# A change to a kernel

A Trainium2 kernel in raw Bass. Each change is traced through the code before it is run; then its result is given, and at the end why.

## The inputs

From the reference program:

~~~python
D_MODEL = 2048
BATCH = 1
SEQ = 256
DEPTH = 1
GRID_W = 64
CTX_LEN = 256
HA = 8
DK_A = 128
DV_A = 128
WK_A = HA * DK_A
WA = HA * DV_A
CHUNK_A = 64
POOL_WINDOWS = (2, 4, 8, 16)
N_POOL = 4
POOL_GW = 256
WB = N_POOL * POOL_GW
HQ = 8
HKV = 2
GQ = HQ // HKV
HD = 128
WC = HQ * HD
WINDOW = 128
BLOCK_Q = 128
ROPE_THETA = 10000.0
N_BRANCH = 3
BRANCH_W = 1024
D_FF = 4 * D_MODEL
N_ADA = 6
LN_EPS = 1e-5
RMS_EPS = 1e-6
ALPHA = (2.0 * DEPTH) ** 0.25
BETA = (8.0 * DEPTH) ** -0.25
COL_AQ = 0
COL_AI = COL_AQ + WK_A
COL_AG = COL_AI + WA
COL_AFF = COL_AG + WA
COL_AFB = COL_AFF + WK_A
COL_B = COL_AFB + WK_A
COL_CQ = COL_B + WB
COL_CK = COL_CQ + WC
COL_CV = COL_CK + HKV * HD
COL_GATE = COL_CV + HKV * HD
N_COLS = COL_GATE + N_BRANCH * D_MODEL
kernel_name = 'hybrid_dit_hgrn2_pool_swa_trunk'
_drawn_inputs = setup_inputs
def setup_inputs(seed: int = 0) -> dict:
    key = jax.random.key(seed)
    ks = jax.random.split(key, 20)
    def nrm(k, shape, s):
        return jax.random.normal(k, shape, jnp.float32) * s
    return {
        'x': nrm(ks[0], (BATCH, SEQ, D_MODEL), 1.0),
        'c': nrm(ks[1], (BATCH, D_MODEL), 1.0),
        'ctx': nrm(ks[2], (BATCH, CTX_LEN, D_MODEL), 1.0),
        'c_ctx': nrm(ks[3], (D_MODEL,), 1.0),
        'w_ada': nrm(ks[4], (DEPTH, D_MODEL, N_ADA * D_MODEL), 0.3 * D_MODEL ** -0.5),
        'b_ada': nrm(ks[5], (DEPTH, N_ADA * D_MODEL), 0.02),
        'w_in': nrm(ks[6], (DEPTH, D_MODEL, N_COLS), D_MODEL ** -0.5),
        'hgrn_lb': nrm(ks[7], (DEPTH, 2, WK_A), 0.1),
        'hgrn_norm': 1.0 + nrm(ks[8], (DEPTH, WA), 0.1),
        'pool_w': nrm(ks[9], (DEPTH, N_POOL, POOL_GW, POOL_GW), POOL_GW ** -0.5),
        'pool_scale': 1.0 + nrm(ks[10], (DEPTH, WB), 0.1),
        'attn_sink': nrm(ks[11], (DEPTH, HQ), 0.5),
        'w_branch': nrm(ks[12], (DEPTH, N_BRANCH, BRANCH_W, D_MODEL), BRANCH_W ** -0.5),
        'w_out': nrm(ks[13], (DEPTH, D_MODEL, D_MODEL), BETA * D_MODEL ** -0.5),
        'ln1_g': 1.0 + nrm(ks[14], (DEPTH, D_MODEL), 0.1),
        'ln1_b': nrm(ks[15], (DEPTH, D_MODEL), 0.02),
        'w_ff1': nrm(ks[16], (DEPTH, D_MODEL, D_FF), D_MODEL ** -0.5),
        'w_ff2': nrm(ks[17], (DEPTH, D_FF, D_MODEL), BETA * D_FF ** -0.5),
        'ln2_g': 1.0 + nrm(ks[18], (DEPTH, D_MODEL), 0.1),
        'ln2_b': nrm(ks[19], (DEPTH, D_MODEL), 0.02),
    }
def setup_inputs(seed=0):
    import zlib
    import numpy as np
    out = dict(_drawn_inputs(seed))
    spreads = {}
    factors = {'ctx': 8.0,
     'c_ctx': 8.0,
     'b_ada': 3.76,
     'hgrn_norm': 23.758,
     'pool_scale': 8.0,
     'attn_sink': 8.0,
     'ln1_b': 2.745,
     'ln2_b': 2.931}
    for name, (base, spread) in spreads.items():
        noise = np.random.default_rng([zlib.crc32(name.encode()), seed]).standard_normal(out[name].shape)
        drawn = base * np.exp(spread * noise) if base else spread * noise
        out[name] = jnp.asarray(drawn.astype(out[name].dtype))
    for name, factor in factors.items():
        out[name] = (out[name] * factor).astype(out[name].dtype)
    return out
~~~

## The kernel

This version passes the check below. Parts that the changes do not touch are left out, as marked.

~~~python
from contextlib import ExitStack
import numpy as np
import concourse.bass as bass
from concourse import mybir
F32 = mybir.dt.float32
F32R = mybir.dt.float32r
U8 = mybir.dt.uint8
ALU = mybir.AluOpType
ACT = mybir.ActivationFunctionType
AX = mybir.AxisListType.X
P = 128
D = 2048
T = 256
C = 256
# ... lines 15 to 17 left out
HEADS = 8
HD = 128
# ... lines 20 to 22 left out
RMS_EPS = 1e-6
SCALE = HD ** -0.5
# ... lines 25 to 27 left out
RAW = 4
EXTRA = 4
PAN_AQ, PAN_AI, PAN_AG, PAN_AF, PAN_B, PAN_CQ, PAN_CKV, PAN_GATE = 0, 2, 4, 6, 10, 12, 14, 15
V_C, V_CC, V_BADA, V_NORM, V_PSC, V_L1G, V_L1B, V_SINK, NV = (
    0, 16, 32, 128, 136, 144, 160, 176, 184)
# ... lines 33 to 39 stand in the diff
        self.count = {"s": 0, "p": 0, "a": 0}
        self.split_order = []
        self.ring = RAW + EXTRA
        self.slots, self.uses, self.holder = [], [], []
    def add(self, kind, name, n, src, index):
        self.place[name, n] = at = len(self.order)
        slot = at % self.ring
        before = [m for m in range(at) if self.slots[m] == slot]
# ... lines 48 to 64 left out
def stream():
# ... lines 66 to 100 left out
    for j, branch in enumerate(BRANCHES):
        for pp in range(4):
            for q in range(4):
                panel("gates", 24 * j + 6 * pp, q, "w_in", 4 * (PAN_GATE + 4 * branch + pp) + q)
                if j and q in (0, 2):
                    summed()
            for q in range(2):
                panel("gates", 24 * j + 6 * pp + 4, q, "w_br", 8 * branch + 2 * pp + q)
# ... lines 109 to 119 left out
class Panels:
    def __init__(self):
        self.used = self.blocks = 0
        self.emptied = {"A": 0, "V": 0}
        self.bank = {}
        self.last, self.base, self.before, self.own = {}, {}, {}, {}
# ... lines 126 to 135 left out
        self.before[name, first] = [self.bank.get(b) for b in banks]
# ... lines 137 to 140 left out
def panels():
    pn = Panels()
    four = (0, 1, 2, 3)
    for first in (0, 4, 8):
        pn.add("vals", first, 4, four, "A")
    for it in range(4):
        pn.add("forget", 4 * it, 4, four, "A")
    pn.add("query", 0, 4, four, "A")
# ... lines 149 to 152 left out
    for j in range(3):
        for pp in range(4):
            pn.add("gates", 24 * j + 6 * pp, 4, (0, 1), "A")
            pn.add("gates", 24 * j + 6 * pp + 4, 2, (2, 3), "V")
# ... lines 157 to 165 left out
def build(nc, vecs, cst, rcnt, masks, xT, xtok, rows, w_ada, w_in, pool_w, w_br, w_out, w_f1, w_f2, outT):
    weights_of = {"w_ada": w_ada, "w_in": w_in, "w_br": w_br, "w_out": w_out, "w_f1": w_f1, "w_f2": w_f2}
    with ExitStack() as ctx:
        KB = 1024
# ... lines 170 to 172 left out
        def at(name, shape, off, dt=F32):
            return nc.alloc_sbuf_tensor_at(name, shape, dt, offset=base + int(off))
# ... lines 175 to 177 left out
        wlo = at("wlo", [P, 4, 2, PW], 48 * KB, F32R)
        hCL = at("hCL", [P, KT, 2, C + T], 64 * KB, F32R)
        hC, hL = hCL[:, :, :, 0:C], hCL[:, :, :, C:]
        def ctx_half(name, first, n):
            whole = at(name, [P, n, C + T], 64 * KB + first * 2 * KB)
# ... lines 183 to 190 stand in the diff
        g1b = ctx_half("g1b", 16, 8)
        res = at("res", [P, 2, D], 64 * KB)
        acc = at("acc", [P, 2, D], 80 * KB)
        g2b = at("g2b", [P, D], 96 * KB)
        lng = at("lng", [P, D], 112 * KB)
        lnb = at("lnb", [P, D], 120 * KB)
        xin = at("xin", [P, KT, 2, T], 128 * KB)
        lfk = at("lfk", [P, 2 * HEADS, T], 128 * KB)
        lf = at("lf", [P, 2 * HEADS, T], 144 * KB)
        m_t = at("m_t", [P, 2, D], 128 * KB)
        yR = [at("yR0", [P, HEADS, 2, T], 144 * KB, F32R), at("yR1", [P, HEADS, 2, T], 168 * KB, F32R)]
        h2 = at("h2", [P, KT, 2, T], 128 * KB, F32R)
        vl = at("vl", [P, 2, HEADS * HD], 160 * KB)
        vc = at("vc", [P, 2, HEADS * HD], 168 * KB)
        lv = [at("lv0", [P, 2, 4, T], 168 * KB), at("lv1", [P, 2, 4, T], 200 * KB)]
        st = at("st", [P, 2 * HEADS, HD], 176 * KB)
        sR = at("sR", [P, KT, 32], 176 * KB)
        ak = at("ak", [P, 2, C + T], 184 * KB)
# ... lines 209 to 218 left out
        zLs = [at("zL0", [P, C + T], 208 * KB), at("zL1", [P, C + T], 212 * KB)]
        zm = at("zm", [P, C + T], 214 * KB)
        pT = at("pT", [P, 2, 4, T], 192 * KB)
        qr = at("qr", [P, 4, T], 192 * KB)
        qs = at("qs", [P, 4, T], 162 * KB)
# ... lines 224 to 232 stand in the diff
        vg = at("vg", [P, 2, PW], 208 * KB)
        sg_st = at("sg_st", [P, 2, PW], 212 * KB)
        avg = at("avg", [P, 4, HD], 208 * KB)
        asum = at("asum", [P, PW], 210 * KB)
        sg = at("sg", [P, 2, PW], 212 * KB)
# ... lines 238 to 242 left out
        cs = at("cs", [P, NK], 216 * KB)
        vv = at("vv", [P, NV], 216 * KB + 3616)
# ... lines 245 to 249 left out
        col = at("col", [P, 2, 8], 216 * KB + 6080)
        ones = at("ones", [P, P], 222 * KB)
        main = ctx.enter_context(nc.psum_tensor("main", [P, 4, 512], F32))
        side = ctx.enter_context(nc.psum_tensor("side", [P, 4, 512], F32))
        ADA_PS = 448
        def sem(name):
            return ctx.enter_context(nc.semaphore(name))
# ... lines 257 to 261 left out
        freed = {"A": sem("freed_by_act"), "V": sem("freed_by_dve")}
        (vec_in, mods_in, cst_in, mask_in, pool_ld, ax_ld, g1_ld, ln_ld, g2_ld, stored, silu_sig, silu_in, silu_hi, am_out, am_used,
         h_tmp, h_hi, h_lo, z_log, z_arg, key_in, key_tr, key_cp, st_ps, st_cp, asum_ps, bc_used, lv_arg,
         lv_exp, lv_op, lv_sc, lv_cp, vg_in, o_exp, o_op, o_ps, o_sq, o_ms, o_rs, y_done, gs_sig, at_sw, at_rot,
         at_v, at_sc, at_max, at_exp, at_norm, at_tr, at_cp, at_o, at_y, y_hi, y_lo, pool_diff, pool_ps, pool_y, m_done,
         m_tr, m_hi, m_lo, ax_in, var_in, rs_out, nm_out, h2_tr, h2_hi, h2_lo, x1_done, hid_lo, y_out, cleared) = (
            sem(x) for x in (
            "vec_in mods_in cst_in mask_in pool_ld ax_ld g1_ld ln_ld g2_ld stored silu_sig silu_in silu_hi am_out am_used "
            "h_tmp h_hi h_lo z_log z_arg key_in key_tr key_cp st_ps st_cp asum_ps bc_used lv_arg "
            "lv_exp lv_op lv_sc lv_cp vg_in o_exp o_op o_ps o_sq o_ms o_rs y_done gs_sig at_sw at_rot "
            "at_v at_sc at_max at_exp at_norm at_tr at_cp at_o at_y y_hi y_lo pool_diff pool_ps pool_y m_done "
# ... lines 273 to 278 left out
        def keys_of(unit):
            return slice(384, 512) if unit % 2 == 0 else slice(256, 384)
# ... lines 281 to 314 left out
        def _(act):
            A = nc.scalar.activation
            drain = nc.scalar.drain
            def split(name, n, halves=(0, 1)):
                slot = ST.slot(name, n)
                act.wait_ge(raw_full[slot], ST.full(name, n))
                for h in halves:
# ... lines 322 to 325 left out
                    nc.scalar.copy(whi[:, q % 4], slots[slot][:, 2 * h:2 * h + 2]).then_inc(hi_made, 1)
            def split_after(name, n):
                if ST.following(name, n):
                    split(*ST.following(name, n))
            def blk(name, first, b):
                act.wait_ge(blk_done, PN.base[name, first] + b + 1)
            act.dma_start(vv[:], vecs).then_inc(vec_in, 16)
            act.dma_start(cs[:], cst).then_inc(cst_in, 16)
            act.wait_ge(vec_in, 16)
            A(sm[:].rearrange("p v k -> p (v k)"), vv[:, V_C:V_C + 2 * KT], ACT.Sigmoid).then_inc(silu_sig, 1)
            act.wait_ge(silu_in, 1)
            act.wait_ge(cleared, 1)
            nc.scalar.copy(sR[:, :, 0:2], sm[:].rearrange("p v k -> p k v")).then_inc(silu_hi, 1)
            def sums_out(n):
# ... lines 340 to 342 left out
                nc.scalar.copy(am[:, n % 2], side[:, 1 + n % 2]).then_inc(am_out, 1)
            def modulated(kc):
                for kt in range(4 * kc, 4 * kc + 4):
                    act.wait_ge(h_tmp, kt + 1)
                    nc.scalar.copy(hCL[:, kt, 0], ht[:, kt % 2].rearrange("p v t -> p (v t)")).then_inc(h_hi, 1)
# ... lines 348 to 359 left out
            for n in range(3, 12):
                split_after("vals", n)
                if n % 4 == 3:
                    t = n // 4
                    for b in range(4):
# ... lines 365 to 371 left out
                        nc.scalar.copy(dst, main[:, b]).then_inc(freed["A"], 1)
            def key_copy(it):
                act.wait_ge(key_tr, it + 1)
                nc.scalar.copy(kcT[:], side[:, 0:2].rearrange("p a b -> p (a b)")).then_inc(key_cp, 1)
            def state_copy(it):
                act.wait_ge(st_ps, it + 1)
                nc.scalar.copy(st[:, 4 * it:4 * it + 4].rearrange("p a b -> p (a b)"), side[:, 2]).then_inc(st_cp, 1)
            def gate_log(it, b):
# ... lines 380 to 385 left out
                A(L[:], L[:], ACT.Ln, bias=1.0).then_inc(z_log, 1)
            def gate_keys(it, b):
                act.wait_ge(z_arg, it * 4 + b + 1)
                A(kctx[:, b], zLs[b % 2][:, 0:C], ACT.Exp).then_inc(key_in, 1)
            act.wait_ge(cleared, 2)
            nc.scalar.preload_act_table_set("natural_log_exp_and_others")
            for it in range(4):
                for k in range(4):
                    split_after("forget", 4 * it + k)
# ... lines 395 to 405 left out
                for b in range(4):
                    blk("forget", 4 * it, b)
                    nc.scalar.copy(z4[:, b], main[:, b]).then_inc(freed["A"], 1)
            for k in range(8):
                split_after("query", k)
# ... lines 411 to 418 left out
                if k == 3:
                    for b in range(4):
                        blk("query", 0, b)
                        nc.scalar.copy(q_t[:, b], main[:, b, 0:T]).then_inc(freed["A"], 1)
# ... lines 423 to 426 left out
            def inverse_rms(i):
                nc.scalar.preload_act_table_set("natural_log_exp_and_others")
                act.wait_ge(o_ms, i + 1)
                A(o_r[i], side[:, 0:2].rearrange("p a (c b) -> p (a c) b", b=T), ACT.Ln, scale=4.0 / HD,
                  bias=4.0 * RMS_EPS)
                drain()
                A(o_r[i], o_r[i], ACT.Exp, scale=-0.5).then_inc(o_rs, 1)
                nc.scalar.preload_act_table_set("exp_and_others")
            def swap(h):
                g4 = cq[:, 4 * h:4 * h + 4]
                drain()
                nc.scalar.copy(qs[0:64], g4[64:128])
                nc.scalar.copy(qs[64:128], g4[0:64])
                nc.scalar.copy(ks[0:64, 0], ak[64:128, h, C:])
                nc.scalar.copy(ks[64:128, 0], ak[0:64, h, C:]).then_inc(at_sw, 1)
            nc.scalar.preload_act_table_set("exp_and_others")
            for i in range(2):
                for k in range(12):
                    split_after("mix", 12 * i + k)
                    if i and k == 0:
                        inverse_rms(0)
                    if k < 9:
                        act.wait_ge(lv_arg, i * 9 + k + 1)
                        t = lv[k % 2][:].rearrange("p a e t -> p (a e t)")
                        A(t, t, ACT.Exp).then_inc(lv_exp, 1)
                    if k == 10:
                        act.wait_ge(lv_sc, i * 9 + 9)
                        A(lv[0][:, 0], lf[:, 4 * i:4 * i + 4], ACT.Exp)
                        A(lv[0][:, 1], lf[:, 4 * i + 8:4 * i + 12], ACT.Exp).then_inc(o_exp, 1)
                    if k == 11:
                        act.wait_ge(o_ps, i + 1)
                        A(o_s[i], side[:, 2:4].rearrange("p a (c b) -> p (a c) b", b=T), ACT.Square).then_inc(o_sq, 1)
                    if k == 3:
                        for b in range(4):
                            blk("mix", 12 * i, b)
                            A(ya[:, i * 4 + b], main[:, b, 0:T], ACT.Tanh, scale=0.5).then_inc(gs_sig, 1)
                    if k == 7:
                        for b in range(4):
                            blk("mix", 12 * i + 4, b)
                            nc.scalar.copy(cq[:, i * 4 + b], main[:, b, 0:T]).then_inc(freed["A"], 1)
# ... lines 467 to 474 stand in the diff
                    blk("gates", first, t)
                    A(sg[:, t], main[:, t], ACT.Tanh, scale=0.5).then_inc(freed["A"], 1)
# ... lines 477 to 531 stand in the diff
                act.wait_ge(m_tr, pp + 1)
                src = side[:, 2 * (pp % 2):2 * (pp % 2) + 2].rearrange("p a (c b) -> p (a c) b", b=T)
                nc.scalar.mul(mR[:, 4 * pp:4 * pp + 4, 0], src, 0.5).then_inc(m_hi, 1)
            for pp in range(4):
                for k in range(6):
                    split_after("gates", 48 + 6 * pp + k)
                    if k == 3:
                        gate_out(2, pp)
# ... lines 540 to 545 left out
            for n in range(15):
                split_after("out", n)
                if n == 0:
                    act.wait_ge(blk_done, PN.base["gates", 70] + 2)
# ... lines 550 to 552 left out
            def inverse_std(n, t):
                act.wait_ge(var_in, 2 * n + t + 1)
                A(rs[:, t:t + 1], mv[:, t, 1:2], ACT.Ln, bias=LN_EPS)
                drain()
                A(rs[:, t:t + 1], rs[:, t:t + 1], ACT.Exp, scale=-0.5).then_inc(rs_out, 1)
# ... lines 558 to 561 left out
            for q in range(4):
                A(res[:, 0, cols(q)], res[:, 0, cols(q)], ACT.Identity, scale=rs[:, 0:1],
                  bias=nm[:, 0:1]).then_inc(n_done[0], 1)
# ... lines 565 to 567 left out
            def h2_high(q):
# ... lines 569 to 571 left out
                src = side[:, 2 * (q % 2):2 * (q % 2) + 2].rearrange("p a (c b) -> p (a c) b", b=T)
                def affine(out, n):
                    k = 4 * q + n
                    return A(out, src[:, n], ACT.Identity, scale=mods2[:, KT + k:KT + k + 1],
                             bias=mods2[:, k:k + 1])
# ... lines 577 to 584 left out
            split_after("mlp", 0)
            h2_high(2)
            split_after("mlp", 1)
            h2_high(3)
            for f in range(4):
                for n in range(32):
                    if f or n >= 2:
                        split_after("mlp", 32 * f + n)
# ... lines 593 to 605 left out
        def _(pool):
# ... lines 607 to 609 left out
            TT = nc.gpsimd.tensor_tensor
            drain = nc.gpsimd.drain
            def two_parts(out, src, count):
                one = ones[:, 0:1].unsqueeze(2) if len(src.shape) == 3 else ones[:, 0:1]
                one = one.to_broadcast(list(src.shape))
                TT(out[0], src, one, ALU.mult)
# ... lines 616 to 653 left out
            def rotate(h):
                cos, sin = cs[:, K_COS:K_COS + T], cs[:, K_SIN:K_SIN + T]
                cos4 = cos.unsqueeze(1).to_broadcast([P, 4, T])
                sin4 = sin.unsqueeze(1).to_broadcast([P, 4, T])
                pool.wait_ge(at_sw, h + 1)
                if h:
                    pool.wait_ge(at_sc, 8)
                TT(qr[:], cq[:, 4 * h:4 * h + 4], cos4, ALU.mult)
                TT(qs[:], qs[:], sin4, ALU.mult)
                TT(ks[:, 1], ak[:, h, C:], cos, ALU.mult)
                TT(ks[:, 0], ks[:, 0], sin, ALU.mult)
                drain()
                TT(qr[:], qr[:], qs[:], ALU.add)
                TT(ak[:, h, C:], ks[:, 0], ks[:, 1], ALU.add).then_inc(at_rot, 1)
            def group_values(h):
                nc.gpsimd.tensor_copy(avg[:], av[:, :, HD * h:HD * (h + 1)]).then_inc(at_v, 1)
# ... lines 670 to 680 stand in the diff
                    pool.wait_ge(freed["V"], PN.own["gates", 24 * j + 6 * pp + 4] + t + 1)
                    rows_m = m_t[:, t, cols(pp)].rearrange("p (a b) -> p a b", b=C)
                    TT(rows_m, rows_m, gz[:, 2 * t:2 * t + 2], ALU.add).then_inc(m_done, 1)
            pool.wait_ge(pool_ld, 32)
            nc.gpsimd.memset(pin[:], 0.0)
            for n in range(4):
                x2 = xb[:, 2 * n:2 * n + 2]
                drain()
                nc.gpsimd.tensor_copy(pin[:, :, 8:8 + T], x2)
                src, lo, hi = pin, 0, 272
                for step in range(n + 1):
# ... lines 692 to 696 left out
                    TT(win[step % 2][:, :, lo:hi], src[:, :, lo - left:hi - left], src[:, :, lo + right:hi + right],
                       ALU.add)
                    src = win[step % 2]
                drain()
                d2 = pd[:, 2 * n:2 * n + 2]
                TT(d2, src[:, :, 8:8 + T], rc_sb[:, n:n + 1].to_broadcast([P, 2, T]), ALU.mult)
                drain()
# ... lines 704 to 712 stand in the diff
                    for b in range(4):
                        drain()
                        pool.wait_ge(freed["V"], PN.own["mlp", first] + b + 1)
                        TT(sq[:, b], sq[:, b], sq[:, b], ALU.mult)
                        drain()
# ... lines 718 to 721 left out
        def _(dve):
            TT, TS, STT = nc.vector.tensor_tensor, nc.vector.tensor_scalar, nc.vector.scalar_tensor_tensor
# ... lines 724 to 731 left out
            def split_after(name, n):
                if ST.following(name, n):
                    split(*ST.following(name, n))
            def blk(name, first, b):
                dve.wait_ge(blk_done, PN.base[name, first] + b + 1)
            def ada_sum(n):
# ... lines 738 to 741 left out
                for j in range(CK):
                    s = sm[:, 0, k * CK + j:k * CK + j + 1]
                    if k == 0 and j == 0:
                        last = TS(asum[:], slots[slot][:, j], s, None, ALU.mult)
                    else:
                        drain()
                        last = STT(asum[:], slots[slot][:, j], s, asum[:], ALU.mult, ALU.add)
                last.then_inc(ada_used, 1)
            def gate1_out(n):
                dve.wait_ge(g1_ld, 16)
                dve.wait_ge(asum_ps, 9 + n)
                TT(in_rows(g1b, n), in_rows(g1b, n), as_rows(side[:, 2]), ALU.add).then_inc(bc_used, 1)
            def gate2_out(n):
                dve.wait_ge(g2_ld, 16)
                dve.wait_ge(asum_ps, 13 + n)
                TT(g2b[:, cols(n)], g2b[:, cols(n)], side[:, 2], ALU.add).then_inc(bc_used, 1)
            nc.vector.memset(ones[:], 1.0)
            dve.wait_ge(silu_sig, 1)
            TT(sm[:].rearrange("p v k -> p (v k)"), sm[:].rearrange("p v k -> p (v k)"), vv[:, V_C:V_C + 2 * KT],
               ALU.mult).then_inc(silu_in, 1)
            def mods_out(kc):
                sh, sc = slice(4 * kc, 4 * kc + 4), slice(KT + 4 * kc, KT + 4 * kc + 4)
                dve.wait_ge(am_used, 2 * kc + 2)
                TT(mods1[:, sh], side[:, 0, 8 * kc:8 * kc + 8].rearrange("p (c v) -> p c v", v=2),
                   vv[:, V_BADA + 4 * kc:V_BADA + 4 * kc + 4].unsqueeze(2).to_broadcast([P, 4, 2]), ALU.add)
                STT(mods1[:, sc], side[:, 0, 32 + 8 * kc:40 + 8 * kc].rearrange("p (c v) -> p c v", v=2), 1.0,
                    vv[:, V_BADA + KT + 4 * kc:V_BADA + KT + 4 * kc + 4].unsqueeze(2).to_broadcast([P, 4, 2]),
                    ALU.add, ALU.add)
                drain()
            def modulate(kc):
# ... lines 772 to 776 left out
                for k in range(4 * kc, 4 * kc + 4):
                    if k >= 2:
                        drain()
                    TS(ht[:, k % 2, 0], xin[:, k, 0], mods1[:, KT + k, 1:2], mods1[:, k, 1:2], ALU.mult, ALU.add)
                    TS(ht[:, k % 2, 1], xin[:, k, 1], mods1[:, KT + k, 0:1], mods1[:, k, 0:1],
                       ALU.mult, ALU.add).then_inc(h_tmp, 1)
# ... lines 783 to 826 left out
            for it in range(4):
                for k in range(4):
                    split_after("forget", 4 * it + k)
# ... lines 830 to 833 left out
            for k in range(8):
                split_after("query", k)
# ... lines 836 to 840 left out
            def level_operands(i, k):
                t = lv[k % 2]
                dve.wait_ge(lv_exp, i * 9 + k + 1)
                if LEVELS[k]:
                    TT(t[:, 0], t[:, 0], q_t[:, 4 * i:4 * i + 4], ALU.mult).then_inc(lv_op, 1)
                else:
                    TT(t[:, 1], t[:, 0], t[:, 1], ALU.add).then_inc(lv_op, 1)
            def level_scores(i, k):
# ... lines 849 to 851 left out
                for tile in range(2):
                    src = side[:, 2 * (k % 2) + tile].rearrange("p (e t) -> p e t", e=4)
# ... lines 854 to 860 left out
            def outputs(i):
                dve.wait_ge(o_rs, i + 1)
                TT(o_r[i], o_r[i], side[:, 2:4].rearrange("p a (c b) -> p (a c) b", b=T), ALU.mult)
                drain()
                for e in range(4):
                    last = STT(ya[:, i * 4 + e], o_r[i][:, e], vv[:, i * 4 + (V_NORM + e):i * 4 + (V_NORM + e + 1)],
                               ya[:, i * 4 + e], ALU.mult, ALU.mult)
                last.then_inc(y_done, 1)
            for i in range(2):
                for k in range(12):
                    if 1 <= k < 10:
                        level_operands(i, k - 1)
                    split_after("mix", 12 * i + k)
                    if i == k == 0:
                        dve.wait_ge(asum_ps, 8)
                        dve.wait_ge(cleared, 2)
                        TT(mods2[:], side[:, 3, ADA_PS:ADA_PS + 2 * KT], vv[:, V_BADA + 48:V_BADA + 80],
# ... lines 878 to 882 left out
                    if k == 10:
                        dve.wait_ge(o_exp, i + 1)
                        q4 = q_t[:, 4 * i:4 * i + 4]
                        TT(lv[0][:, 0], lv[0][:, 0], q4, ALU.mult)
                        TT(lv[0][:, 1], lv[0][:, 1], q4, ALU.mult).then_inc(o_op, 1)
                    if k == 3:
                        for b in range(4):
                            blk("mix", 12 * i, b)
                            dve.wait_ge(gs_sig, i * 4 + b + 1)
                            STT(ya[:, i * 4 + b], ya[:, i * 4 + b], 1.0, main[:, b, 0:T], ALU.add,
                                ALU.mult).then_inc(freed["V"], 1)
                    if k == 11:
                        for b in range(4):
                            blk("mix", 12 * i + 8, b)
                            nc.vector.tensor_copy(xb[:, i * 4 + b], main[:, b, 0:T]).then_inc(freed["V"], 1)
            l1g, l1b = vv[:, V_L1G:V_L1G + KT], vv[:, V_L1B:V_L1B + KT]
            sh2, sc2 = mods2[:, 0:KT], mods2[:, KT:2 * KT]
            drain()
            STT(shift[:], sc2, 1.0, l1b, ALU.add, ALU.mult)
            drain()
            TT(sh2, sh2, shift[:], ALU.add)
# ... lines 904 to 910 stand in the diff
                for t in range(2):
                    dve.wait_ge(freed["A"], PN.own["gates", first - 4] + t + 1)
                    blk("gates", first, t)
                    if j == 0:
                        STT(m_t[:, t, cols(pp)], sg[:, t], 1.0, main[:, 2 + t], ALU.add,
                            ALU.mult).then_inc(freed["V"], 1)
                    else:
                        n = 8 * (j - 1) + 2 * pp + t
                        if n >= 2:
# ... lines 920 to 970 stand in the diff
                STT(mR[:, 4 * pp:4 * pp + 4, 1], src, 0.5, mR[:, 4 * pp:4 * pp + 4, 0].bitcast(F32),
                    ALU.mult, ALU.subtract).then_inc(m_lo, 1)
            for pp in range(4):
                for k in range(6):
                    split_after("gates", 48 + 6 * pp + k)
                    if pp == 0 and k == 1:
                        branch_low(2)
# ... lines 978 to 982 left out
                    if k == 4 and pp % 2:
                        gate1_out(2 + pp // 2)
                    if k == 5:
                        branch_out(2, pp)
            def out_rows(i, t):
                blk("out", 4 * i, t)
                out = res[:, t, cols(i)]
                TT(out.rearrange("p (a b) -> p a b", b=C), as_rows(main[:, 2 * (i % 2) + t]), in_rows(g1b, i),
                   ALU.mult).then_inc(freed["V"], 1)
# ... lines 992 to 998 left out
            for n in range(15):
                split_after("out", n)
# ... lines 1001 to 1006 left out
            def second_rows(q):
                TS(res[:, 1, cols(q)], res[:, 1, cols(q)], mv[:, 1, 0:1], rs[:, 1:2],
                   ALU.subtract, ALU.mult).then_inc(n_done[1], 1)
            out_rows(3, 0)
            dve.wait_ge(rs_out, 1)
            TS(nm[:, 0:1], mv[:, 0, 0:1], -1.0, rs[:, 0:1], ALU.mult, ALU.mult).then_inc(nm_out, 1)
# ... lines 1013 to 1018 left out
            def h2_low(q):
                src = side[:, 2 * (q % 2):2 * (q % 2) + 2].rearrange("p a (c b) -> p (a c) b", b=T)
                dve.wait_ge(h2_hi, 2 * q + 1)
                drain()
                for n in range(2):
                    k = 4 * q + n
                    TS(h4[:, q % 2, n], src[:, n], mods2[:, KT + k:KT + k + 1], mods2[:, k:k + 1], ALU.mult, ALU.add)
# ... lines 1026 to 1039 left out
            def ff_out(f, i, t):
# ... lines 1041 to 1046 left out
                else:
                    out = res[:, t, cols(i)]
                    TT(out, src, g2b[:, cols(i)], ALU.mult).then_inc(freed["V"], 1)
# ... lines 1050 to 1056 left out
            def last_rows(t):
                dve.wait_ge(rs_out, 3 + t)
                for q in range(4):
# ... lines 1060 to 1063 left out
                    STT(out, out, rs[:, t:t + 1], lnb[:, cols(q)], ALU.mult, ALU.add).then_inc(y_out, 1)
# ... lines 1065 to 1111 left out
        def _(pe):
            mm = nc.tensor.matmul
# ... lines 1114 to 1240 left out
            def ada_spread(n):
                pe.wait_ge(ada_used, n * 4 + 4)
                if n > 8:
                    pe.wait_ge(bc_used, n - 8)
                mm(side[:, 2], ones[:], asum[:], start=True, stop=True).then_inc(asum_ps, 1)
# ... lines 1246 to 1289 left out
            def states(it):
                pe.wait_ge(key_cp, it + 1)
                for b in range(4):
                    for tile in range(2):
                        last = mm(side[:, 2, HD * b:HD * (b + 1)], kcT[:, C * b + P * tile:C * b + P * (tile + 1)],
# ... lines 1295 to 1317 left out
            def level(i, k):
# ... lines 1319 to 1324 left out
                elif i:
                    pe.wait_ge(y_done, i)
                elif k:
                    pe.wait_ge(mods_in, 1)
                for tile in range(2):
                    other = 1 - tile if h == 128 else tile
                    for e in range(4):
                        q = lv[k % 2][:, 0, e] if h else q_t[:, 4 * i + e]
                        last = mm(side[:, 2 * (k % 2) + tile, P * e:P * (e + 1)], lv[k % 2][:, 1, e, P * tile:P * (tile + 1)],
                                  q[:, P * other:P * (other + 1)], start=True, stop=True)
                last.then_inc(lv_sc, 1)
            def outputs(i):
# ... lines 1337 to 1339 left out
                for e in range(4):
                    out = side[:, 2 + e // 2, T * (e % 2):T * (e % 2 + 1)]
                    own = slice(HD * e, HD * (e + 1))
                    mm(out, vg[:, 0, own], pT[:, 0, e], start=True, stop=False)
                    mm(out, vg[:, 1, own], pT[:, 1, e], start=False, stop=False)
                    mm(out, sg_st[:, 0, own], lv[0][:, 0, e], start=False, stop=False)
                    last = mm(out, sg_st[:, 1, own], lv[0][:, 1, e], start=False, stop=True)
                last.then_inc(o_ps, 1)
            for i in range(2):
                def beside(k):
# ... lines 1350 to 1353 left out
                    if k == 11:
                        pe.wait_ge(o_sq, i + 1)
                        for n in range(2):
                            last = mm(side[:, n], ones[:], o_s[i][:, 2 * n:2 * n + 2], start=True, stop=True)
                        last.then_inc(o_ms, 1)
                for n in range(3):
                    features("mix", 12 * i + 4 * n, hCL, C, C + T, between=lambda k, n=n: beside(4 * n + k))
            def branch(j, pp, between):
                first = 24 * j + 6 * pp
# ... lines 1363 to 1410 stand in the diff
                for n in range(2):
# ... lines 1412 to 1417 stand in the diff
                    pe.wait_ge(m_lo, pp - 1)
# ... lines 1419 to 1425 stand in the diff
                        last = nc.tensor.transpose(out, m_t[:, t, PW * pp + P * f:PW * pp + P * (f + 1)],
                                                   cs[:, K_ID:K_ID + P])
                last.then_inc(m_tr, 1)
            for pp in range(4):
                def beside_last(k):
# ... lines 1431 to 1437 stand in the diff
                branch(2, pp, beside_last)
            for i in range(4):
                tokens("out", 4 * i, 4, 2 * (i % 2), mR, ready=lambda k: pe.wait_ge(m_lo, k + 1),
                       between=lambda k: merged(3) if i == 0 and k == 0 else None, apart=2 if i == 3 else 0)
            def normalized(q, t):
# ... lines 1443 to 1445 left out
                for f in range(4):
                    out = side[:, 2 * (q % 2) + f // 2, T * (f % 2) + P * t:T * (f % 2) + P * (t + 1)]
                    last = nc.tensor.transpose(out, res[:, t, PW * q + P * f:PW * q + P * (f + 1)],
                                               cs[:, K_ID:K_ID + P])
# ... lines 1450 to 1455 left out
            for f in range(4):
# ... lines 1457 to 1463 left out
                for i in range(4):
                    tokens("mlp", 32 * f + 16 + 4 * i, 4, 2 * (i % 2), hid,
                           ready=lambda k: pe.wait_ge(hid_lo, 16 * f + 4 * k + 4),
                           between=lambda k: ada_spread(12 + f) if i == 0 and k == 0 else None,
                           apart=2 if f == i == 3 else 0)
def constants():
    cst = np.zeros((P, NK), np.float32)
    cst[:, K_ID:K_ID + P] = np.eye(P)
    q, k = np.arange(P)[:, None], np.arange(P)[None, :]
    cst[:, K_TRI:K_TRI + P] = np.where(k <= q, 0.0, NEG)
    cst[:, K_TRI + P:K_TRI + 2 * P] = np.where(k >= q, 0.0, NEG)
# ... lines 1475 to 1495 left out
def kernel(**inputs):
# ... lines 1497 to 1500 left out
    vecs = np.concatenate([columns(a["c"][0]), columns(a["c_ctx"]), columns(a["b_ada"][0]),
                           columns(a["hgrn_norm"][0]), columns(a["pool_scale"][0]), columns(a["ln1_g"][0]),
                           columns(a["ln1_b"][0]),
                           np.broadcast_to(a["attn_sink"][0], (P, HEADS))], axis=1)
# ... lines 1505 to 1527 left out
~~~

## The check

Each version is built for the chip and then run in the instruction-level simulator with its race detector on. The run must end, and the outputs must be finite and agree with the reference within bounds. A version can fail by a data race, a semaphore race, a deadlock, NaN or inf, wrong values, a read of memory that it has not written, or a refusal by the build. The simulator fills memory that was never written with NaN and refuses most reads of bytes that still belong to an earlier tile.

## Change 1, to the kernel above

~~~diff
--- before.py
+++ after.py
@@ -33,7 +33,8 @@
 K_ID, K_TRI, K_COS, K_SIN, K_SEL, NK = 0, 128, 384, 640, 896, 898
 R_BG1, R_BG2, R_L1G, R_L1B, R_L2G, R_L2B = range(6)
 SUMS = (12, 13, 14, 15, 16, 17, 18, 19, 8, 9, 10, 11, 20, 21, 22, 23)
-BRANCHES = (0, 2, 1)
+BRANCHES = (0, 1, 2)
+ATTEND = 2
 class Stream:
     def __init__(self):
         self.order, self.place, self.nth = [], {}, {}
@@ -183,8 +184,8 @@
             return whole[:, :, 0:C]
         q_t = ctx_half("q_t", 0, HEADS)
         ya = ctx_half("ya", 8, HEADS)
-        cq = ctx_half("cq", 16, HEADS)
-        xb = ctx_half("xb", 24, HEADS)
+        cq = ctx_half("cq", 24, HEADS)
+        xb = ctx_half("xb", 16, HEADS)
         pw_sb = ctx_half("pw_sb", 0, 8)
         rc_sb = ctx_half("rc_sb", 8, 4)
         gz = ctx_half("gz", 12, 4)
@@ -224,9 +225,9 @@
         pr = at("pr", [P, 2, C + T], 196 * KB)
         prT = at("prT", [P, 2, 4, T], 200 * KB)
         ks = at("ks", [P, 2, T], 160 * KB)
-        pin = at("pin", [P, 2, 272], 160 * KB)
-        win = [at("win0", [P, 2, 272], 160 * KB + 2304), at("win1", [P, 2, 272], 160 * KB + 4608)]
-        pd = at("pd", [P, HEADS, T], 200 * KB)
+        pin = at("pin", [P, 2, 272], 168 * KB)
+        win = [at("win0", [P, 2, 272], 168 * KB + 2304), at("win1", [P, 2, 272], 168 * KB + 4608)]
+        pd = at("pd", [P, HEADS, T], 176 * KB)
         ax = at("ax", [P, 2, D], 192 * KB)
         o_s = [cq[:, 4:8], lv[1][:, 0]]
         o_r = [xb[:, 4:8], lv[1][:, 1]]
@@ -467,8 +468,8 @@
             act.wait_ge(vg_in, 2)
             swap(0)
             def branch_high(j):
-                act.wait_ge(*((y_done, 2), (at_y, 8), (pool_y, 8))[j])
-                nc.scalar.copy(yR[j % 2][:, :, 0], (ya, cq, xb)[j]).then_inc(y_hi, 1)
+                act.wait_ge(*((y_done, 2), (pool_y, 8), (at_y, 8))[j])
+                nc.scalar.copy(yR[j % 2][:, :, 0], (ya, xb, cq)[j]).then_inc(y_hi, 1)
             def gate_out(j, pp):
                 first = 24 * j + 6 * pp
                 for t in range(2):
@@ -477,55 +478,50 @@
             def attended(h, e):
                 act.wait_ge(at_o, h * 4 + e + 1)
                 nc.scalar.copy(cq[:, h * 4 + e], side[:, 3, 0:T]).then_inc(at_y, 1)
-            for h in range(2):
-                for k in range(12):
-                    split_after("gates", 12 * h + k)
-                    if h == 0 and k == 0:
+            def attend(h, k):
+                u, odd = divmod(k - ATTEND - 2, 2)
+                if not odd and 0 <= u < 8:
+                    act.wait_ge(at_max, h * 8 + u + 1)
+                    c = col[:, u % 2]
+                    A(pr[:, u % 2], side[:, u % 2], ACT.Exp, bias=c[:, 2:3], scale=SCALE, accum_out=c[:, 3:4])
+                    sink = h * 4 + (V_SINK + u // 2)
+                    A(c[:, 4:5], vv[:, sink:sink + 1], ACT.Exp, bias=c[:, 2:3]).then_inc(at_exp, 1)
+                u, odd = divmod(k - ATTEND - 4, 2)
+                if not odd and 0 <= u < 8:
+                    act.wait_ge(at_tr, h * 8 + u + 1)
+                    nc.scalar.copy(prT[:, (u // 2) % 2, :, (u % 2) * P:(u % 2 + 1) * P],
+                                   side[:, 2].rearrange("p (a b) -> p a b", a=4)).then_inc(at_cp, 1)
+                e, rest = divmod(k - ATTEND - 8, 4)
+                if not rest and 0 <= e < 4:
+                    attended(h, e)
+            def pools_out():
+                for b in range(8):
+                    act.wait_ge(pool_ps, b // 2 * 2 + 2 if b < 6 else b + 1)
+                    A(xb[:, b], side[:, (b % 7) // 2, (b % 7) % 2 * T:(b % 7) % 2 * T + T], ACT.Identity,
+                      scale=vv[:, V_PSC + b:V_PSC + b + 1]).then_inc(pool_y, 1)
+                branch_high(1)
+            for j in range(2):
+                for k in range(24):
+                    split_after("gates", 24 * j + k)
+                    if j == k == 0:
                         inverse_rms(1)
-                    if h == 0 and k == 1:
+                    if j == 0 and k == 1:
                         branch_high(0)
-                    if h == 0 and k == 5:
+                    if j == 0 and k == 5:
                         act.wait_ge(y_lo, 1)
                         act.dma_start(pw_sb, pool_w).then_inc(pool_ld, 16)
                         act.dma_start(rc_sb, rcnt).then_inc(pool_ld, 16)
-                    if h == 0 and k == 8:
+                    if j == 0 and k == 8:
                         act.wait_ge(at_rot, 1)
                         swap(1)
-                    if h and k == 0:
-                        attended(0, 3)
-                    if k in (6, 8, 10):
-                        attended(h, (k - 6) // 2)
-                    u = k - 4
-                    if 0 <= u < 8:
-                        act.wait_ge(at_tr, h * 8 + u + 1)
-                        nc.scalar.copy(prT[:, (u // 2) % 2, :, (u % 2) * P:(u % 2 + 1) * P],
-                                       side[:, 2].rearrange("p (a b) -> p a b", a=4)).then_inc(at_cp, 1)
-                    u = k - 2
-                    if 0 <= u < 8:
-                        act.wait_ge(at_max, h * 8 + u + 1)
-                        c = col[:, u % 2]
-                        A(pr[:, u % 2], side[:, u % 2], ACT.Exp, bias=c[:, 2:3], scale=SCALE,
-                          accum_out=c[:, 3:4])
-                        sink = h * 4 + (V_SINK + u // 2)
-                        A(c[:, 4:5], vv[:, sink:sink + 1], ACT.Exp, bias=c[:, 2:3]).then_inc(at_exp, 1)
-                    if k in (3, 9):
-                        gate_out(0, 2 * h + k // 6)
-            for pp in range(4):
-                for k in range(6):
-                    split_after("gates", 24 + 6 * pp + k)
-                    if pp == k == 0:
-                        attended(1, 3)
-                    if k == 3:
-                        gate_out(1, pp)
-                    if pp == 0 and k == 0:
-                        branch_high(1)
-                    if pp == 0 and k == 2:
+                    if j and k == 2:
                         act.wait_ge(y_lo, 2)
                         act.dma_start(g1b, spread(R_BG1).rearrange("p (a b) -> p a b", b=C)).then_inc(g1_ld, 16)
-            for b in range(8):
-                act.wait_ge(pool_ps, b // 2 * 2 + 2 if b < 6 else b + 1)
-                A(xb[:, b], side[:, (b % 7) // 2, (b % 7) % 2 * T:(b % 7) % 2 * T + T], ACT.Identity,
-                  scale=vv[:, V_PSC + b:V_PSC + b + 1]).then_inc(pool_y, 1)
+                    attend(j, k)
+                    if k % 6 == 3:
+                        gate_out(j, k // 6)
+                if j == 0:
+                    pools_out()
             branch_high(2)
             act.dma_start(ax[:], xtok).then_inc(ax_ld, 16)
             def merged_hi(pp):
@@ -670,11 +666,6 @@
             rotate(0)
             pool.wait_ge(o_ps, 2)
             group_values(0)
-            rotate(1)
-            pool.wait_ge(at_o, 4)
-            group_values(1)
-            pool.wait_ge(at_o, 8)
-            drain()
             def merge(j, pp):
                 for t in range(2):
                     drain()
@@ -704,9 +695,12 @@
                 last = TT(d2, d2, x2, ALU.subtract)
                 if n == 3:
                     last.then_inc(pool_diff, 1)
-                merge(1, n)
-            for pp in range(4):
-                merge(2, pp)
+            rotate(1)
+            pool.wait_ge(at_o, 4)
+            group_values(1)
+            for j in range(1, 3):
+                for pp in range(4):
+                    merge(j, pp)
             for f in range(4):
                 for i in range(4):
                     first = 32 * f + 4 * i
@@ -904,7 +898,7 @@
             STT(sc2, sc2, 1.0, l1g, ALU.add, ALU.mult)
             def branch_low(j):
                 dve.wait_ge(y_hi, j + 1)
-                TT(yR[j % 2][:, :, 1], (ya, cq, xb)[j], yR[j % 2][:, :, 0].bitcast(F32),
+                TT(yR[j % 2][:, :, 1], (ya, xb, cq)[j], yR[j % 2][:, :, 0].bitcast(F32),
                    ALU.subtract).then_inc(y_lo, 1)
             def branch_out(j, pp):
                 first = 24 * j + 6 * pp + 4
@@ -920,51 +914,46 @@
                             dve.wait_ge(m_done, n - 1)
                         STT(gz[:, 2 * t:2 * t + 2], as_rows(sg[:, t]), 1.0, as_rows(main[:, 2 + t]),
                             ALU.add, ALU.mult).then_inc(freed["V"], 1)
-            for h in range(2):
-                for k in range(12):
-                    split_after("gates", 12 * h + k)
-                    if h == 0 and k == 0:
+            def attend(h, k):
+                u, odd = divmod(k - ATTEND - 3, 2)
+                if not odd and 0 <= u < 8:
+                    c = col[:, u % 2]
+                    drain()
+                    dve.wait_ge(at_exp, h * 8 + u + 1)
+                    TT(c[:, 5:6], c[:, 3:4], c[:, 4:5], ALU.add)
+                    drain()
+                    nc.vector.reciprocal(c[:, 6:7], c[:, 5:6])
+                    drain()
+                    TS(pr[:, u % 2], pr[:, u % 2], c[:, 6:7], None, ALU.mult).then_inc(at_norm, 1)
+                u, odd = divmod(k - ATTEND - 1, 2)
+                if not odd and 0 <= u < 8:
+                    c, s = col[:, u % 2], side[:, u % 2]
+                    sink = h * 4 + (V_SINK + u // 2)
+                    drain()
+                    dve.wait_ge(at_sc, h * 8 + u + 1)
+                    TT(s[:, keys_of(u)], s[:, keys_of(u)],
+                       cs[:, K_TRI + P * (u % 2):K_TRI + P * (u % 2 + 1)], ALU.add)
+                    drain()
+                    nc.vector.reduce_max(c[:, 0:1], s, AX)
+                    drain()
+                    TS(c[:, 1:2], c[:, 0:1], SCALE, vv[:, sink:sink + 1], ALU.mult, ALU.max)
+                    drain()
+                    TS(c[:, 2:3], c[:, 1:2], -1.0, None, ALU.mult).then_inc(at_max, 1)
+            for j in range(2):
+                for k in range(24):
+                    split_after("gates", 24 * j + k)
+                    if j == k == 0:
                         outputs(1)
-                    if h == 0 and k == 1:
-                        branch_low(0)
-                    u = k - 3
-                    if 0 <= u < 8:
-                        c = col[:, u % 2]
-                        drain()
-                        dve.wait_ge(at_exp, h * 8 + u + 1)
-                        TT(c[:, 5:6], c[:, 3:4], c[:, 4:5], ALU.add)
-                        drain()
-                        nc.vector.reciprocal(c[:, 6:7], c[:, 5:6])
-                        drain()
-                        TS(pr[:, u % 2], pr[:, u % 2], c[:, 6:7], None, ALU.mult).then_inc(at_norm, 1)
-                    u = k - 2
-                    if 0 <= u < 8:
-                        c, s = col[:, u % 2], side[:, u % 2]
-                        sink = h * 4 + (V_SINK + u // 2)
-                        drain()
-                        dve.wait_ge(at_sc, h * 8 + u + 1)
-                        TT(s[:, keys_of(u)], s[:, keys_of(u)],
-                           cs[:, K_TRI + P * (u % 2):K_TRI + P * (u % 2 + 1)], ALU.add)
-                        drain()
-                        nc.vector.reduce_max(c[:, 0:1], s, AX)
-                        drain()
-                        TS(c[:, 1:2], c[:, 0:1], SCALE, vv[:, sink:sink + 1], ALU.mult, ALU.max)
-                        drain()
-                        TS(c[:, 2:3], c[:, 1:2], -1.0, None, ALU.mult).then_inc(at_max, 1)
-                    if k % 6 == 5:
-                        branch_out(0, 2 * h + k // 6)
-            for pp in range(4):
-                for k in range(6):
-                    split_after("gates", 24 + 6 * pp + k)
-                    if pp == 0 and k == 1:
-                        branch_low(1)
-                    if k in (0, 2):
+                    if k == 1:
+                        branch_low(j)
+                    if j and k % 6 in (0, 2):
                         ada_sum(done)
                         done += 1
-                    if k == 4 and pp % 2:
-                        gate1_out(pp // 2)
-                    if k == 5:
-                        branch_out(1, pp)
+                    attend(j, k)
+                    if j and k % 12 == 10:
+                        gate1_out(k // 12)
+                    if k % 6 == 5:
+                        branch_out(j, k // 6)
             def merged_lo(pp):
                 dve.wait_ge(m_hi, pp + 1)
                 src = side[:, 2 * (pp % 2):2 * (pp % 2) + 2].rearrange("p a (c b) -> p (a c) b", b=T)
@@ -1363,48 +1352,46 @@
                 tokens("gates", first, 4, 0, hL, between=between)
                 tokens("gates", first + 4, 2, 2, yR[j % 2], ready=lambda k: pe.wait_ge(y_lo, j + 1),
                        between=lambda k: between(4 + k))
-            for h in range(2):
-                def attend(k):
-                    u = k
-                    if u < 8:
-                        if u == 0:
-                            pe.wait_ge(at_rot, h + 1)
+            def attend(h, k):
+                u, odd = divmod(k - ATTEND, 2)
+                if not odd and 0 <= u < 8:
+                    if u == 0:
+                        pe.wait_ge(at_rot, h + 1)
+                        if h == 0:
                             pe.wait_ge(o_rs, 2)
-                        if u >= 2:
-                            pe.wait_ge(at_exp, h * 8 + u - 1)
-                        mm(side[:, u % 2], qr[:, u // 2, P * (u % 2):P * (u % 2 + 1)], ak[:, h],
-                           start=True, stop=True).then_inc(at_sc, 1)
-                    u = k - 3
-                    if 0 <= u < 8:
-                        pe.wait_ge(at_norm, h * 8 + u + 1)
-                        if u:
-                            pe.wait_ge(at_cp, h * 8 + u)
-                        for n in range(4):
-                            last = nc.tensor.transpose(side[:, 2, P * n:P * (n + 1)], pr[:, u % 2, P * n:P * (n + 1)],
-                                                       cs[:, K_ID:K_ID + P])
-                        last.then_inc(at_tr, 1)
-                    u = k - 4
-                    if 0 <= u < 8 and u % 2:
-                        e = u // 2
-                        pe.wait_ge(at_cp, h * 8 + u + 1)
-                        if u == 1:
-                            pe.wait_ge(at_v, h + 1)
-                        if e:
-                            pe.wait_ge(at_y, h * 4 + e)
-                        for n in range(4):
-                            last = mm(side[:, 3, 0:T], avg[:, n], prT[:, e % 2, n], start=n == 0, stop=n == 3)
-                        last.then_inc(at_o, 1)
-                for p in range(2):
-                    branch(0, 2 * h + p, lambda k, p=p: attend(6 * p + k))
+                        else:
+                            pe.wait_ge(pool_y, 8)
+                    if u >= 2:
+                        pe.wait_ge(at_exp, h * 8 + u - 1)
+                    mm(side[:, u % 2], qr[:, u // 2, P * (u % 2):P * (u % 2 + 1)], ak[:, h],
+                       start=True, stop=True).then_inc(at_sc, 1)
+                u, odd = divmod(k - ATTEND - 3, 2)
+                if not odd and 0 <= u < 8:
+                    pe.wait_ge(at_norm, h * 8 + u + 1)
+                    if u:
+                        pe.wait_ge(at_cp, h * 8 + u)
+                    if h and u == 3:
+                        pe.wait_ge(bc_used, 1)
+                    for n in range(4):
+                        last = nc.tensor.transpose(side[:, 2, P * n:P * (n + 1)], pr[:, u % 2, P * n:P * (n + 1)],
+                                                   cs[:, K_ID:K_ID + P])
+                    last.then_inc(at_tr, 1)
+                e, rest = divmod(k - ATTEND - 7, 4)
+                if not rest and 0 <= e < 4:
+                    pe.wait_ge(at_cp, h * 8 + 2 * e + 2)
+                    if e == 0:
+                        pe.wait_ge(at_v, h + 1)
+                    else:
+                        pe.wait_ge(at_y, h * 4 + e)
+                    for n in range(4):
+                        last = mm(side[:, 3, 0:T], avg[:, n], prT[:, e % 2, n], start=n == 0, stop=n == 3)
+                    last.then_inc(at_o, 1)
             for pp in range(4):
-                def spread_gate(k):
-                    if k == 4 and pp % 2:
-                        pe.wait_ge(at_y, 8)
-                        ada_spread(8 + pp // 2)
-                branch(1, pp, spread_gate)
+                branch(0, pp, lambda k: attend(0, 6 * pp + k))
             pe.wait_ge(pool_diff, 1)
-            pe.wait_ge(bc_used, 2)
             for b in range(8):
+                if b == 6:
+                    pe.wait_ge(at_y, 4)
                 if b == 7:
                     pe.wait_ge(pool_y, 2)
                 out = side[:, (b % 7) // 2, (b % 7) % 2 * T:(b % 7) % 2 * T + T]
@@ -1412,6 +1399,13 @@
                     last = mm(out, pw_sb[:, b // 2 * 2 + n, P * (b % 2):P * (b % 2 + 1)], pd[:, b // 2 * 2 + n],
                               start=n == 0, stop=n == 1)
                 last.then_inc(pool_ps, 1)
+            for pp in range(4):
+                def beside_pools(k):
+                    attend(1, 6 * pp + k)
+                    if k == 4 and pp % 2:
+                        pe.wait_ge(at_cp, 11 if pp == 1 else 16)
+                        ada_spread(8 + pp // 2)
+                branch(1, pp, beside_pools)
             def merged(pp):
                 pe.wait_ge(m_done, 8 + 2 * pp + 2)
                 if pp >= 2:
@@ -1419,7 +1413,7 @@
                 if pp % 2:
                     pe.wait_ge(bc_used, 3 + pp // 2)
                 if pp == 0:
-                    pe.wait_ge(pool_y, 8)
+                    pe.wait_ge(at_y, 8)
                 for f in range(4):
                     for t in range(2):
                         out = side[:, 2 * (pp % 2) + f // 2, T * (f % 2) + P * t:T * (f % 2) + P * (t + 1)]
@@ -1431,7 +1425,6 @@
                     if k == 2 and pp:
                         merged(pp - 1)
                     if k == 4 and pp % 2:
-                        pe.wait_ge(pool_y, 8)
                         if pp == 3:
                             pe.wait_ge(m_lo, 2)
                         ada_spread(10 + pp // 2)
~~~

### Trace

1. Hunks in order.
- `BRANCHES` becomes (0, 1, 2), and `ATTEND = 2` is new.
- `cq` and `xb` swap context halves: cq to 24, xb to 16.
- `pin`/`win` move from 160 KB to 168 KB, and `pd` from 200 KB to 176 KB.
- ACT: `branch_high` tuples are reordered. Attention runs on odd or even steps over 24 panels per half. `pools_out` follows j = 0.
- Pool: pooling runs before `rotate(1)`, the `at_o` 8 wait goes, and the merges come last.
- DVE: `branch_low` tuple and the `attend` schedule.
- PE: `attend(0)` beside branch 0, then pool matmuls, then `attend(1)` and `ada_spread(8/9)` beside branch 1. Waits move on side banks 0-3 (`bc_used`, `pool_y`, `at_y`, `at_cp`).

2. Do data and weights agree? Before, j = 1 took branch 2 with `cq` and j = 2 took branch 1 with `xb`. Now j = 1 takes branch 1 with `xb`, j = 2 branch 2 with `cq`. `branch_high` and `branch_low` both use `(ya, xb, cq)`. Columns follow `4 * branch`, and `8 * branch` picks `w_br`. Consistent.

3. Context halves. xb spans 96-112 KB and cq 112-128 KB, low halves only. g1b (first = 16) lies on xb. Its DMA waits `y_lo` 2, which is now `branch_low(1)` reading xb, itself after `y_hi` 2. Pool's xb reads precede `pool_diff`. cq inherits the place and j = 2 role that xb had. `o_s[0]` and `o_r[0]` follow the names and stay disjoint.

4. pin/win at 168 KB: each is 2*272*4 = 2176 bytes, and win1 ends at 168 KB + 6784, below 176 KB. The former holder is lv0 (168-176 KB), last read by PE `outputs(1)`; Pool waits `o_ps` 2 before `group_values(0)` and the memset. pd is 8*256*4 = 8 KB, 176-184 KB, over `st` and `sR`. ACT waits `vg_in` 2 before `swap(0)`, and Pool waits `at_sw` 1, so if the group copies (lines left out) feed `vg_in`, st is dead. yR1 covers 168-184 KB; ACT writes it in `branch_high(1)` after waiting `pool_ps` 8, when PE has read all of pd and Pool has passed `pool_diff`. ks (160-162 KB), qs (162-166), ak (184-188), qr, pr, prT (192-208) and avg (208-210) stay clear of it, as they must with attention half 1 still ahead.

5. Attention steps for h = 0. PE scores u at k = 2+2u; DVE max at 3+2u; ACT exp at 4+2u; DVE norm and PE transpose at 5+2u; ACT prT copy at 6+2u; PE output e at 9+4e; ACT `attended` at 10+4e.
- u = 0: k = 2, 3, 4, 5, 6. u = 3: 8, 9, 10, 11, 12. u = 7: 16, 17, 18, 19, 20. e = 3: PE 21, ACT 22. All fit in 24.
- DVE k = 9: norm(2) waits `at_exp` 3 (ACT k = 8), then max(3) waits `at_sc` 4 (PE k = 8). PE k = 9 waits `at_norm` 3 and `at_cp` 2. No wait points to a later step of its producer, so no cycle.

6. Does placing exp before the copy on ACT break `pr[u % 2]`? Exp u at k = 4+2u overwrites pr of u-2. The copy of u-2 ran at k = 2+2u and waited `at_tr` for it, so PE has read those bytes. For u = 2: exp at 8, copy 0 at 6. Ordered.

7. prT: copy u = 4 (k = 14) overwrites buffer 0, whose reader e = 0 was awaited by `attended(0, 0)` at k = 10. u = 6 (k = 18) follows `attended` e = 1 at 14. At h = 1, `at_o` 4 was awaited at k = 22. For `col`, DVE's max u runs after norm(u-1), which awaited `at_exp` u; ACT's c[3] rewrite follows `at_max`, behind norm(u-2) on DVE.

8. Pool engine. `rotate(1)` waits `at_sw` 2 (ACT k = 8, behind `at_rot` 1) and `at_sc` 8 (PE k = 16). It overwrites qr after all h = 0 scores. `group_values(1)` waits `at_o` 4, the last avg read; PE waits `at_v` 2 at h = 1, e = 0. Does pooling block PE forever? It needs `pool_ld` 32, issued at ACT k = 5 behind `y_lo` 1, and nothing from attention. The removed `at_o` 8 wait guarded the old pin and pd places; the new ones overlap no attention buffer.

9. Pool matmuls on PSUM. b = 0, 1 take bank 0, 2, 3 bank 1, 4, 5 bank 2, 6 bank 3, 7 bank 0 again. Banks 0 and 1: the k = 19 transpose waited `at_norm` 8, behind `at_exp` 8. Bank 2: PE k = 21 waited `at_cp` 8. Bank 3: `at_y` 4 at b = 6. b = 7 waits `pool_y` 2. ACT reads b = 0 only at `pool_ps` 2, when both writes of its bank are done, and b = 7 at 8. No engines meet in a bank.

10. ACT stops in `pools_out` until `pool_ps` 8. PE needs for it only `pool_diff`, `at_y` 4 (already issued) and `pool_y` 2, and gates panel 23 was split earlier. DVE at j = 1, k = 1 waits `y_hi` 2, which ACT gives right after. ACT k = 2 waits `y_lo` 2, given by that DVE step. It unwinds.

11. h = 1 start: PE waits `pool_y` 8, which frees all four banks, including bank 3 for e = 0, which has no `at_y` wait. `at_rot` 2 covers qr and ak[:, 1].

12. `ada_spread(8)` in bank 2 at k = 10. PE waits `at_cp` 11, that is 8+3 for u = 2, copied at ACT k = 10. It needs `ada_used` 36; DVE sums at k = 0, 2, 6, 8. DVE `gate1_out(0)` at k = 10 waits `asum_ps` 9, and PE at k = 11 (u = 3) waits `bc_used` 1 before the next transposes. The next `asum` rewrite, DVE k = 12, is behind the `asum_ps` wait. `ada_spread(9)` at k = 22 waits `at_cp` 16 (ACT k = 20), with no transposes left.

13. Removed `bc_used` 2: `ada_spread(10)` waits `n - 8` = 2 itself, and `merged(1)` waits 3. Its removed `pool_y` 8 was met at step 11. `merged(0)` uses banks 0-1 and waits `at_y` 8.

14. `branch_high(2)` writes yR0 after `at_y` 8. The outputs behind it follow branch 0's yR0 matmuls, and the Trainium skill states MATMULs complete in program order. The ax DMA (192-208 KB) follows on ACT, after the last reads of qr, pr and prT.

15. Merges: DVE n = 2 waits `m_done` 1; Pool reaches merge(1, 0) after `at_o` 4, already due before branch 1. gz (88-96 KB) overlies ya, consumed at `y_lo` 1, and is clear of rc_sb (80-88 KB). Operands keep their engines; none of Pool's is in PSUM.

16. No fault found. The riskiest access is `ada_spread(8)` sharing bank 2 with half 1's transposes, closed by `at_cp` 11 and `bc_used` 1. The other is yR1 over pd, closed by `pool_ps` 8. What remains open sits in left-out address lines and the split look-ahead. The forecast is a pass.

Verdict before the run: it passes the check (chance of passing: 88 in 100).

### Result

The version passed the check. It also gave the right result on a Trainium2 chip.

## Why change 1 passed

A near version failed with a data race:

~~~text
RaceCondition: Single-core race (core 0)
WRITE(lnb_72) without proper synchronization with prior op WRITE(g1b_67) which is DVE instruction #870, but this WRITE is only synchronized with DVE instructions through #869. The current op is SDMA packets on HWDGE queue of Activation (qActDynamicHW) engines 0,1,2,3,4,5,6,7,8,9,10,11,12,13,14,15 (#8 on engine 0).
Prior Instruction I-5358 : DVE TensorTensor wait:S[asum_ps]>=12 out=[dt.float32@g1b_67_set+3072:[[4096, 128], [512, 2], [1, 256]]] in=[dt.float32@g1b_67_set+3072:[[4096, 128], [512, 2], [1, 256]], dt.float32@side_set+1024:[[2048, 128], [1, 512]]] op=AluOpType.add  update:S[bc_used]++1
[cut]
~~~

From that version to this one:

~~~diff
--- before.py
+++ after.py
@@ -185,10 +185,10 @@
         q_t = ctx_half("q_t", 0, HEADS)
         ya = ctx_half("ya", 8, HEADS)
-        cq = ctx_half("cq", 16, HEADS)
-        xb = ctx_half("xb", 24, HEADS)
+        cq = ctx_half("cq", 24, HEADS)
+        xb = ctx_half("xb", 16, HEADS)
         pw_sb = ctx_half("pw_sb", 0, 8)
         rc_sb = ctx_half("rc_sb", 8, 4)
         gz = ctx_half("gz", 12, 4)
-        g1b = ctx_half("g1b", 24, 8)
+        g1b = ctx_half("g1b", 16, 8)
         res = at("res", [P, 2, D], 64 * KB)
         acc = at("acc", [P, 2, D], 80 * KB)
~~~

The most delicate placement is `g1b`. Its DMA is issued at `if j and k == 2`, at the start of the second attention half, so it needs a branch buffer already consumed by then. Pooling is now j = 1, and its `xb` is read for the last time by `branch_low(1)`. The line `act.wait_ge(y_lo, 2)` therefore protects `g1b = ctx_half("g1b", 16, 8)` only because `xb` now sits at 16. `cq`, still in use by attention, sits at 24.

The near version kept `cq` at 16 and `xb` at 24 and put `g1b` at 24. That also places it over `xb`, but at 112-128 KB, where `lng` (112 KB) and `lnb` (120 KB) lie. The message names the pair. The DVE add of `gate1_out(3)`, `wait:S[asum_ps]>=12`, writes from element 3072, which is 112 + 12 = 124 KB, inside `lnb`. The `lnb` DMA was ordered with DVE only through #869, and that add is #870.

With `g1b` at 96-112 KB, `lnb` touches none of its bytes, so that pair cannot exist. `g2b` does overlie `g1b`. The wait before its DMA is left out, but its place relative to `g1b` is unchanged from the earlier passing kernel. The rule, two writes to the same bytes need an order, comes from the message.

The trace in hindsight. The forecast was right. Step 3 decided most of it: `g1b` over `xb`, closed by `y_lo` 2. It did not examine the later tenants `lng`, `lnb` and `g2b`, so the hazard in the near version's message was never tested.

Step 8 is false where it says the pooling needs "nothing from attention". The `pool_ld` DMAs are issued on ACT at k = 5, behind the k = 4 exp of `attend(0, 4)`, which waits `at_max` 1. No cycle follows, since `rotate(0)` precedes the pooling on Pool.

The other recounted numbers hold, among them `at_cp` 11, `bc_used` 1 and the 6784-byte end of `win1`. Step 4's `vg_in` argument rested on left-out lines, as did the split look-ahead in step 16. The pass settles both for the simulator.

To carry over. When a reordering of branches changes which buffer dies first, check a buffer placed over the dead one against both its old tenant's last read and every later tenant of the same bytes, with the wait before each DMA.
